# A change to a kernel

A Trainium2 kernel in Tile. Each change is traced through the code before it is run; then its result is given, and at the end why.

## The inputs

From the reference program:

~~~python
D_MODEL = 1024
BATCH = 1
SEQ = 1024
DEPTH = 2
GRID_W = 64
CTX_LEN = 256
NORM_EPS = 1e-6
NA_HEADS = 4
NA_HEAD_DIM = 64
NA_ROWS = 8
NA_COLS = 16
NA_QCOLS = 16
NA_KCOLS = NA_QCOLS + NA_COLS
NA_WIDTH = NA_HEADS * NA_HEAD_DIM
DF_HEADS = 4
DF_HEAD_DIM = 32
DF_WIDTH = DF_HEADS * 2 * DF_HEAD_DIM
DF_Q_BLOCK = 128
ROPE_BASE = 10000.0
SSM_HEADS = 8
SSM_HEAD_DIM = 64
SSM_D_INNER = SSM_HEADS * SSM_HEAD_DIM
SSM_GROUPS = 2
SSM_STATE = 128
SSM_CONV = 5
SSM_CHUNK = 128
SSM_CONV_DIM = SSM_D_INNER + 2 * SSM_GROUPS * SSM_STATE
D_MIX = NA_WIDTH + DF_WIDTH + SSM_D_INNER
IN_SPLITS = (NA_WIDTH, NA_WIDTH, NA_WIDTH, DF_WIDTH, DF_WIDTH, DF_WIDTH, SSM_D_INNER, SSM_CONV_DIM, 2 * SSM_HEADS)
IN_COLS = sum(IN_SPLITS)
D_FF = 2816
FFN_CONV = 3
kernel_name = 'hymba_style_na_diff_ssd_block'
~~~

The reference program's inputs, by name, type and shape:

~~~text
x: float32 [1, 1024, 1024]
c: float32 [1, 1024]
ctx: float32 [1, 256, 1024]
c_ctx: float32 [1024]
w_ada: float32 [2, 1024, 6144]
b_ada: float32 [2, 6144]
g_mix: float32 [2, 1024]
g_ffn: float32 [2, 1024]
w_in: float32 [2, 1024, 3088]
na_q_gain: float32 [2, 64]
na_k_gain: float32 [2, 64]
na_rpb: float32 [2, 4, 15, 31]
df_q_gain: float32 [2, 32]
df_k_gain: float32 [2, 32]
df_lambda: float32 [2, 4, 32]
df_subln: float32 [2, 64]
ssm_conv_w: float32 [2, 5, 1024]
ssm_conv_b: float32 [2, 1024]
ssm_dt_bias: float32 [2, 2, 8]
ssm_a_log: float32 [2, 2, 8]
ssm_d: float32 [2, 8]
ssm_norm: float32 [2, 512]
w_out: float32 [2, 1024, 1024]
ffn_w_up: float32 [2, 1024, 5632]
ffn_conv_w: float32 [2, 3, 2816]
ffn_conv_b: float32 [2, 2816]
ffn_w_down: float32 [2, 2816, 1024]
~~~

## The kernel

This version passes the check below. Parts that the changes do not touch are left out, as marked.

~~~python
from contextlib import ExitStack, contextmanager
import math
import numpy as np
import concourse.bass as bass
import concourse.tile as tile
from concourse import mybir
from concourse._compat import with_exitstack
F32 = mybir.dt.float32
F32R = mybir.dt.float32r
ACTF = mybir.ActivationFunctionType
ALU = mybir.AluOpType
AX = mybir.AxisListType
PSUM = bass.MemoryType.PSUM
DRAM = bass.MemoryType.DRAM
D = 1024
KT = 8
SEQ = 1024
CTX = 256
T = SEQ + CTX
NL = 2
GRID_W = 64
EPS = 1e-6
NF = 22
NBIG = -1e30
EB = 6
SR = 1.2
PA = 0
WB = 2
OORD = (4, 5, 6, 7, 2, 3, 0, 1)
XP = 0
NB = 12
XN = (0, 0)
PD = 0
DG = lambda b, qt, hh: True
MARK = lambda *a: None
V_CW = 0
V_CB = V_CW + 40
V_FW = V_CB + 8
V_FB = V_FW + 66
V_NAQ = V_FB + 22
V_NAK = V_NAQ + 1
V_DFQ = V_NAK + 1
V_DFK = V_DFQ + 1
V_SUB = V_DFK + 1
V_DSK = V_SUB + 1
V_SN = V_DSK + 4
V_LAM = V_SN + 4
V_DTB = V_LAM + 128
V_ALOG = V_DTB + 16
NV = V_ALOG + 16
C_ID = 0
C_ONE = 128
C_BD32 = 256
C_BD64 = 384
C_ROPE = 512
C_PI = 640
C_SI = 768
C_I16 = 896
C_S2 = 912
NCST = 914
C_SE = NCST
C_PE = NCST + 128
B_XBC = 0
B_Z = 8
B_DFQ = 12
B_DFK = 14
B_DFV = 16
B_NAQ = 18
B_NAK = 20
B_NAV = 22
@with_exitstack
def hybrid_kernel(ctx, tc, xin, cc, w_ada, bada, gmf, w_in, w_dt, w_out, w_up, w_dn, vec, cst, rope, nab, out):
    nc = tc.nc
    V, S, G, PE, SP = nc.vector, nc.scalar, nc.gpsimd, nc.tensor, nc.sync
    const = ctx.enter_context(tc.tile_pool(name="const", bufs=1))
# ... lines 76 to 80 left out
    def act(**kw):
        ins = S.activation(**kw)
        f = kw["func"]
        if f == ACTF.Silu:
            last_silu[0] = ins
            if last_exp[0] is not None:
                tc.add_manual_dep(ins.ins, last_exp[0].ins.name, nosync, reason="table")
        elif f in (ACTF.Exp, ACTF.Ln) and anchor[0] is not None:
            tc.add_manual_dep(ins.ins, anchor[0].ins.name, nosync, reason="table")
            cur_exp[0] = ins
        return ins
    def exp_tables():
        ins = S.preload_act_table_set("natural_log_exp_and_others")
        tc.add_manual_dep(ins.ins, last_silu[0].ins.name, nosync, reason="table")
        anchor[0] = ins
    def silu_tables():
        last_exp[0] = cur_exp[0]
    w_p = ctx.enter_context(tc.tile_pool(name="w", bufs=3))
    ps_p = ctx.enter_context(tc.tile_pool(name="ps", bufs=1, space=PSUM))
    mmx = [None, None]
    def open_mm(**bufs):
        if mmx[0] is not None:
            mmx[0].close()
        mmx[0] = ctx.enter_context(ExitStack())
        mmx[1] = mmx[0].enter_context(tc.tile_pool(name="mm", bufs=1, space=PSUM, reuse_waits="tile")), bufs
    open_mm(mm=3)
    dr = ctx.enter_context(tc.tile_pool(name="dr", bufs=1, space=DRAM))
    @contextmanager
    def prio(off):
        p0 = tc.cur_priority
        tc.cur_priority = p0 + off
        yield
        tc.cur_priority -= off
    def at_prio(gen, off):
        while True:
            with prio(off):
                if next(gen, "end") == "end":
                    return
            yield
    def phase(name, side="left"):
        return tc.tile_pool(name=name, bufs=1, side=side, reuse_waits="tile")
# ... lines 122 to 124 left out
    def bg_step():
        bg_due[0] += bg_rate[0]
        while bg_due[0] >= 1.0:
            bg_due[0] -= 1.0
            next(bg[0], None)
    def bg_finish():
        for _ in bg[0]:
            pass
    cs = const.tile([128, NCST], F32, name="cs")
    SP.dma_start(out=cs, in_=cst[:, 0:NCST])
    vc = const.tile([128, NL, NV], F32, name="vc")
    SP.dma_start(out=vc, in_=vec)
    ccs = const.tile([128, KT, 2], F32, name="ccs")
    SP.dma_start(out=ccs, in_=cc)
    bad = const.tile([128, NL, 48], F32, name="bad")
    SP.dma_start(out=bad, in_=bada)
    gm = const.tile([128, NL, 2, KT], F32, name="gm")
    SP.dma_start(out=gm, in_=gmf)
    epst = const.tile([128, 1], F32, name="epst")
    V.memset(epst, EPS)
    def C(off, n=128, p=128):
        return cs[0:p, off:off + n]
    def vcol(l, off, n=1):
        return vc[:, l, off:off + n]
    ident = C(C_ID)
    tri = const.tile([128, 2, 128], F32R, name="tri")
    sil = ccs
    act(out=sil, in_=ccs, func=ACTF.Silu)
    sil32 = const.tile([128, KT, 32], F32, name="sil32")
    V.memset(sil32, 0.0)
    V.tensor_copy(out=sil32[:, :, 0:2], in_=sil)
    mods = [const.tile([128, 6, KT, 2], F32, name=f"mods{l}") for l in range(NL)]
    amod = [const.tile([128, 2, KT, 2], F32, name=f"amod{l}") for l in range(NL)]
    ALLC = [(0, 512), (512, 512), (1024, 256)]
    MAINC = ALLC[:2]
    hH = [[None] * 3 for _ in range(KT)]
    hL = [[None] * 3 for _ in range(KT)]
    hp = [None, None]
    w_pre = []
    def open_h(nm):
        hp[0] = ExitStack()
        hp[1] = hp[0].enter_context(tc.tile_pool(name=nm, bufs=1, side="right", reuse_waits="tile"))
    def close_h():
        hp[0].close()
        if hxp[1] is not None:
            hxp[0].close()
            hxp[1] = None
    hxp = [None, None]
    def open_hx(nm):
        hxp[0] = ExitStack()
        hxp[1] = hxp[0].enter_context(tc.tile_pool(name=nm, bufs=1, side="right", reuse_waits="tile"))
        new_hx()
    def new_hx():
        for k in range(4, KT):
            hH[k][0] = hxp[1].tile([128, 512], F32R, tag=f"hxH{k}", name=f"hH{k}_0")
            hL[k][0] = hxp[1].tile([128, 512], F32R, tag=f"hxL{k}", name=f"hL{k}_0")
    def new_h(ci=None, y=False):
        h_p = hp[1]
        for i, (_, n) in enumerate(ALLC):
            if ci is None or ci == i:
                if i == 0 and hxp[1] is not None and not y:
                    new_hx()
                for k in range(KT if i or hxp[1] is None else 4):
                    hH[k][i] = h_p.tile([128, n], F32R, tag=f"hH{k}_{i}", name=f"hH{k}_{i}")
                    hL[k][i] = h_p.tile([128, n], F32R, tag=f"hL{k}_{i}", name=f"hL{k}_{i}")
    def hsl(hx, k, t0, n):
        ci = t0 // 512
        o = t0 - ALLC[ci][0]
        return hx[k][ci][:, o:o + n]
    def load_raw(src, pool=None, nb=4):
        w = (pool or w_p).tile([128, 1024], F32, tag="wr", name="wr", bufs=nb if pool else 2)
        SP.dma_start(out=w, in_=src)
        return w
    def load_w(src, eng=None):
        wr = load_raw(src)
        wh = w_p.tile([128, 1024], F32R, tag="wH", name="wH")
        wl = w_p.tile([128, 1024], F32R, tag="wL", name="wL")
        S.copy(out=wh, in_=wr)
        (eng or G).tensor_tensor(out=wl, in0=wr, in1=wh.bitcast(F32), op=ALU.subtract)
        return wh, wl
    def mmt(tag="mm"):
        return mmx[1][0].tile([128, 512], F32, tag=tag, name=tag, bufs=mmx[1][1][tag])
    def pst(tag, bufs):
        return ps_p.tile([128, 512], F32, tag=tag, name=tag, bufs=bufs)
    def split(out_h, out_l, src, eng=None):
        S.copy(out=out_h, in_=src)
        (eng or V).tensor_tensor(out=out_l, in0=src, in1=out_h.bitcast(F32), op=ALU.subtract)
    def ada_half(l, s, e, pool, nb=4):
        pa = mmt() if nb > 4 else pst("o", 1)
        ws = []
# ... lines 215 to 226 left out
    def ada_finish(l, s, k0, nk, pa, pool=None):
        pm = pa[:, 256:512] if nk == 2 else pst("t", 2)
        for k in range(nk):
            if k % 2 == 0:
                row = (pool or const).tile([128, 256], F32, tag="arow", name="arow", bufs=2 if pool else 1)
                V.tensor_copy(out=row, in_=pa[:, k * 128:k * 128 + 256])
            o = k % 2 * 128
            PE.matmul(pm[:, 2 * k:2 * k + 2], row[:, o:o + 128], C(C_S2, 2), start=True, stop=True)
        ks = slice(k0, k0 + nk)
        V.tensor_tensor(out=mods[l][:, s, ks], in0=pm[:, 0:2 * nk].rearrange("p (k r) -> p k r", r=2),
                        in1=bad[:, l, s * 8 + k0:s * 8 + k0 + nk].unsqueeze(2).to_broadcast([128, nk, 2]),
                        op=ALU.add)
        if s in (1, 4):
            i = 0 if s == 1 else 1
            V.scalar_tensor_tensor(out=amod[l][:, i, ks], in0=mods[l][:, s, ks], scalar=1.0,
                                   in1=gm[:, l, i, ks].unsqueeze(2).to_broadcast([128, nk, 2]),
                                   op0=ALU.add, op1=ALU.mult)
    def ada_stream(l, sections, pool):
        for s in sections:
            for e in range(2):
                yield from ada_half(l, s, e, pool)
    def ada_native(pool, todo):
        def loads(l, s, e):
            ws = []
            for j in range(4):
                w = pool.tile([128, 2, 256], F32, tag="wa", name="wa", bufs=WB)
                SP.dma_start(out=w, in_=w_ada[l, j * 256:(j + 1) * 256, s * 1024 + e * 256:s * 1024 + (e + 1) * 256]
                             .rearrange("(k p) c -> p k c", k=2))
                ws.append(w)
            return ws
        todo = [(l, s, e) for l, s in todo for e in range(4)]
        nxt = loads(*todo[0])
        for i, (l, s, e) in enumerate(todo):
            ws = nxt
            if i + 1 < len(todo):
                nxt = loads(*todo[i + 1])
            pa = mmt("ns")
            for k in range(KT):
                g = k % 4
                PE.matmul(pa[32 * g:32 * g + 32, 0:256], sil32[:, k], ws[k // 2][:, k % 2],
                          start=(k < 4), stop=(k >= 4))
            ada_finish(l, s, 2 * e, 2, pa)
            yield
    side = [iter(())]
    def side_step(n=1):
        for _ in range(n):
            next(side[0], None)
    def side_finish():
        for _ in side[0]:
            pass
    def norm_temps(pool):
        tl = lambda nm, n=512: pool.tile([128, n], F32, name=nm)
        return dict(acc=[tl(f"acc{i}", n) for i, (_, n) in enumerate(ALLC)], sq=[tl("sq0"), tl("sq1")],
                    rv=tl("rv"), nt=[tl(f"nt{i}") for i in range(4)])
    def norm_sq(tmp, ci, k, xv):
        n = ALLC[ci][1]
        acc = tmp["acc"][ci][:, :n]
        if k == 0:
            act(out=acc, in_=xv, func=ACTF.Square)
        else:
            sq = tmp["sq"][k % 2][:, :n]
            act(out=sq, in_=xv, func=ACTF.Square)
            V.tensor_tensor(out=acc, in0=acc, in1=sq, op=ALU.add)
    def norm_scale(tmp, ci):
        n = ALLC[ci][1]
        rs = tmp["acc"][ci][:, :n]
        pm = pst("t", 2)
        PE.matmul(pm[:, :n], C(C_ONE), rs, start=True, stop=True)
        rstd(rs, pm[:, :n], 1.0 / D, tmp["rv"][:, :n], tmp["sq"][0][:, :n])
        return rs
    def norm_apply(tmp, l, i, xt, ci, rs=None):
        c0, n = ALLC[ci]
        w = 1 if c0 >= SEQ else 0
        scaled = rs is not None
        if not scaled:
            rs = norm_scale(tmp, ci)
        new_h(ci)
        for k in range(KT):
            t = tmp["nt"][k % len(tmp["nt"])][:, :n]
            xv = xt[k][:, c0:c0 + n]
            if not scaled:
                V.tensor_tensor(out=t, in0=xv, in1=rs, op=ALU.mult)
                xv = t
            act(out=t, in_=xv, func=ACTF.Identity,
                scale=amod[l][:, i, k, w:w + 1], bias=mods[l][:, 3 * i, k, w:w + 1])
            oh, ol = hH[k][ci], hL[k][ci]
            V.tensor_copy(out=oh, in_=t)
            (G if k % 2 else V).tensor_tensor(out=ol, in0=t, in1=oh.bitcast(F32), op=ALU.subtract)
    def rstd(out, ps, scale, v, t=None, bias=epst):
        act(out=v, in_=ps, func=ACTF.Identity, scale=scale, bias=bias)
        act(out=out, in_=v, func=ACTF.Ln)
        act(out=out, in_=out, func=ACTF.Exp, scale=-0.5)
        if t is not None:
            act(out=t, in_=out, func=ACTF.Square)
            V.scalar_tensor_tensor(out=v, in0=t, scalar=-0.5, in1=v, op0=ALU.mult, op1=ALU.mult)
        else:
            V.scalar_tensor_tensor(out=v, in0=out, scalar=-0.5, in1=v, op0=ALU.mult, op1=ALU.mult)
            V.tensor_tensor(out=v, in0=v, in1=out, op=ALU.mult)
        V.scalar_tensor_tensor(out=out, in0=v, scalar=1.5, in1=out, op0=ALU.add, op1=ALU.mult)
    def proj_chunk(wh, wl, c0, n, evac, order=range(KT)):
        ps = mmt()
        for i, k in enumerate(order):
            ks = slice(k * 128, (k + 1) * 128)
            r = hsl(hH, k, c0, n)
            PE.matmul(ps[:, :n], wh[:, ks], r, start=(i == 0), stop=False)
            PE.matmul(ps[:, :n], wh[:, ks], hsl(hL, k, c0, n), start=False, stop=False)
            PE.matmul(ps[:, :n], wl[:, ks], r, start=False, stop=(i == KT - 1))
        evac(ps[:, :n], c0, n)
        bg_step()
    def proj(src, chunks, evac, order=range(KT)):
        wh, wl = load_w(src)
        for c0, n in chunks:
            proj_chunk(wh, wl, c0, n, evac, order)
    def proj_many(ws, chunks, evacs):
        for c0, n in chunks:
            for (wh, wl), ev in zip(ws, evacs):
                proj_chunk(wh, wl, c0, n, ev)
# ... lines 344 to 356 left out
    ud = [dr.tile([8, 128, T], F32, name=f"ud{l}") for l in range(NL)]
    zd = [dr.tile([4, 128, T], F32, name=f"zd{l}") for l in range(NL)]
    qkd = [dr.tile([2, 2, 2, 128, T], F32, name=f"qkd{l}") for l in range(NL)]
    nqd = [dr.tile([2, 2, 2, 128, T], F32, name=f"nqd{l}") for l in range(NL)]
    nvd = [dr.tile([T, 256], F32, name=f"nvd{l}") for l in range(NL)]
    ydd = [dr.tile([8, 2, 128, T], F32, name=f"ydd{l}") for l in range(NL)]
    xtd = [dr.tile([10, 128, 512], F32, name=f"xtd{l}") for l in range(NL)]
    std = [dr.tile([10, 128, 512], F32, name=f"std{l}") for l in range(NL)]
    pvd = [dr.tile([2, 10, 128, 512], F32, name=f"pvd{l}") for l in range(NL)]
    xd = dr.tile([KT, 128, SEQ], F32, name="xd")
    def dfproj(l, dfv, qchunks, lam, gq, gnq, sub, lam_init):
        NT = 10
        with phase(f"dp_{l}", "right") as p:
            MARK(nc, f'dfproj{l}')
            rp = p.tile([128, 2, SEQ], F32, name="rp")
            SP.dma_start(out=rp, in_=rope)
            lv = vc[:, l, V_LAM:V_LAM + 128].rearrange("p (a d) -> p a d", a=4)
            lp = p.tile([128, 2, 32], F32, name="lp")
            V.tensor_tensor(out=lp, in0=lv[:, 0::2], in1=lv[:, 1::2], op=ALU.mult)
            ls = p.tile([128, 2], F32, name="ls")
            V.tensor_reduce(out=ls, in_=lp, axis=AX.X, op=ALU.add)
            le = p.tile([128, 2], F32, name="le")
            act(out=le, in_=ls, func=ACTF.Exp)
            V.tensor_tensor(out=lam, in0=le[:, 0:1], in1=le[:, 1:2], op=ALU.subtract)
            V.tensor_scalar(out=lam, in0=lam, scalar1=lam_init, scalar2=-1.0, op0=ALU.add, op1=ALU.mult)
            V.tensor_scalar(out=gq, in0=vcol(l, V_DFQ), scalar1=32 ** -0.5, scalar2=None, op0=ALU.mult)
            V.tensor_scalar(out=gnq, in0=vcol(l, V_NAQ), scalar1=0.125, scalar2=None, op0=ALU.mult)
            V.tensor_scalar(out=sub, in0=vcol(l, V_SUB), scalar1=1.0 - lam_init, scalar2=None, op0=ALU.mult)
            def dfqk(iq, b):
                gain = gq if iq == 0 else vcol(l, V_DFK)
                def ev(ps, c0, n):
                    tl = lambda nm, bufs=2, dt=F32: p.tile([128, 512], dt, tag=nm, name=nm, bufs=bufs)[:, :n]
                    oh, ol = tl("qoh", 2, F32R), tl("qol", 2, F32R)
                    qs, sq, rs, qn = tl("qs"), ol.bitcast(F32), tl("qrs"), tl("qn")
                    act(out=sq, in_=ps, func=ACTF.Square)
                    pm = pst("t", 2)[:, :n]
                    PE.matmul(pm, C(C_BD32), sq, start=True, stop=True)
                    rstd(rs, pm, 1.0 / 32, oh.bitcast(F32), sq)
                    V.scalar_tensor_tensor(out=qn, in0=ps, scalar=gain, in1=rs, op0=ALU.mult, op1=ALU.mult)
                    if c0 < SEQ:
                        pr = pst("t", 2)[:, :n]
                        PE.matmul(pr, C(C_ROPE), qn, start=True, stop=True)
                        G.tensor_tensor(out=qn, in0=qn, in1=rp[:, 0, c0:c0 + n], op=ALU.mult)
                        V.tensor_tensor(out=qs, in0=pr, in1=rp[:, 1, c0:c0 + n], op=ALU.mult)
                        V.tensor_tensor(out=qn, in0=qn, in1=qs, op=ALU.add)
                    split(oh, ol, qn)
                    SP.dma_start(out=qkd[l][iq, b, 0, :, c0:c0 + n], in_=oh.bitcast(F32))
                    SP.dma_start(out=qkd[l][iq, b, 1, :, c0:c0 + n], in_=ol.bitcast(F32))
                proj(w_in[l, (B_DFQ, B_DFK)[iq] + b], ALLC if iq else qchunks, ev)
            for b in range(2):
                for iq in (1, 0):
                    dfqk(iq, b)
            def evv(ps, t):
                S.copy(out=dfv[:, t, :], in_=ps)
            proj_tm([w_in[l, B_DFV], w_in[l, B_DFV + 1]], range(NT), evv)
    def mixer(l):
        full = l == 0
        qchunks = ALLC if full else MAINC
        NT = 10
        ph = ExitStack()
        keep = ph.enter_context(phase(f"keep{l}"))
        dts = keep.tile([128, NT, 16], F32, name="dts")
        lah = keep.tile([128, 2, NT, 16], F32R, name="lah")
        ecs = keep.tile([128, NT, 16], F32, name="ecs")
        lam = keep.tile([128, 1], F32, name="lam")
        gq = keep.tile([128, 1], F32, name="gq")
        gnq = keep.tile([128, 1], F32, name="gnq")
        sub = keep.tile([128, 1], F32, name="sub")
        lam_init = 0.8 - 0.6 * math.exp(-0.3 * l)
        asx = ExitStack()
        with phase(f"m1_{l}") as p:
            pads = []
            for i in range(2):
                pd = p.tile([128, 1288], F32, name=f"pad{i}")
# ... lines 431 to 433 left out
            def xbc_ev(b):
                pd = pads[b % 2]
                def ev(ps, c0, n):
                    o = 2 + c0 if c0 < SEQ else 1030
                    S.copy(out=pd[:, o:o + n], in_=ps)
                return ev
            def xbc_conv(b):
                pd = pads[b % 2]
                a = p.tile([128, 1284], F32, tag="cacc", name="cacc", bufs=2)
                cw = V_CW + 5 * b
                W = 1284 if full or b < 6 else SEQ
# ... lines 445 to 465 left out
        exp_tables()
        da = ExitStack()
        dfv = da.enter_context(phase(f"dfv{l}")).tile([128, NT, 256], F32, name="dfv")
        with phase(f"sw{l}") as sp:
          dte = sp.tile([128, NT, 16], F32, name="dte")
          tot = sp.tile([128, NT, 16], F32, name="tot")
          with phase(f"dtp{l}") as p:
            MARK(nc, f'dt{l}')
            wdr = p.tile([128, KT, 16], F32, name="wdr")
            SP.dma_start(out=wdr, in_=w_dt[l].rearrange("p (k c) -> p k c", k=KT))
            wdt = p.tile([128, KT, 32], F32R, name="wdt")
            V.tensor_copy(out=wdt[:, :, 0:16], in_=wdr)
            V.tensor_tensor(out=wdt[:, :, 16:32], in0=wdr, in1=wdt[:, :, 0:16].bitcast(F32), op=ALU.subtract)
            dt32 = p.tile([32, T], F32, name="dt32")
# ... lines 480 to 489 left out
            sm = lambda nm: p.tile([128, NT, 16], F32, name=nm)
# ... lines 491 to 507 left out
            ea = p.tile([128, 16], F32, name="ea")
# ... lines 509 to 527 left out
          if True:
# ... lines 529 to 533 left out
            def zblk(b):
                def ev(ps, c0, n):
                    z = p.tile([128, 512], F32, tag="z", name="z", bufs=2)
                    act(out=z[:, :n], in_=ps, func=ACTF.Silu)
                    SP.dma_start(out=zd[l][b, :, c0:c0 + n], in_=z[:, :n])
                proj(w_in[l, B_Z + b], qchunks, ev)
# ... lines 540 to 550 left out
        np_ = npx.enter_context(phase(f"np_{l}", "right"))
        def naqk(iq, b):
            gain = gnq if iq == 0 else vcol(l, V_NAK)
            def ev(ps, c0, n):
                tl = lambda nm, dt=F32, bufs=2: np_.tile([128, 512], dt, tag=nm, name=nm, bufs=bufs)[:, :n]
                qs, ol = tl("aqs"), tl("aqsq", F32R)
                sq = ol.bitcast(F32)
                act(out=sq, in_=ps, func=ACTF.Square)
                pm = pst("t", 2)[:, :n]
                PE.matmul(pm, C(C_BD64), sq, start=True, stop=True)
                oh = tl("aoh", F32R)
                rstd(sq, pm, 1.0 / 64, oh.bitcast(F32))
                V.scalar_tensor_tensor(out=qs, in0=ps, scalar=gain, in1=sq, op0=ALU.mult, op1=ALU.mult)
                if iq == 0 and c0 < SEQ:
                    ohv = oh.rearrange("p (j r c) -> p r j c", j=4, r=8)
                    olv = ol.rearrange("p (j r c) -> p r j c", j=4, r=8)
                    qv = qs.rearrange("p (r j c) -> p r j c", j=4, r=8)
                else:
                    ohv, olv, qv = oh, ol, qs
                S.copy(out=ohv, in_=qv)
                G.tensor_tensor(out=olv, in0=qv, in1=ohv.bitcast(F32), op=ALU.subtract)
                SP.dma_start(out=nqd[l][iq, b, 0, :, c0:c0 + n], in_=oh.bitcast(F32))
                SP.dma_start(out=nqd[l][iq, b, 1, :, c0:c0 + n], in_=ol.bitcast(F32))
            proj(w_in[l, (B_NAQ, B_NAK)[iq] + b], ALLC if iq else qchunks, ev)
# ... lines 575 to 578 left out
        bg_finish()
        sd.close()
        npx.close()
        nvx = ExitStack()
        nv_p = nvx.enter_context(phase(f"nv_{l}", "right"))
        p = da.enter_context(phase(f"da_{l}"))
        def df_stream():
            ks = {}
# ... lines 587 to 591 left out
            def load_k(b):
                t = (p if b == 0 else ksp[0]).tile([128, 4, T], F32R, tag="ks", name="ks")
                for j in range(4):
                    SP.dma_start(out=t[32 * j:32 * j + 32].bitcast(F32),
                                 in_=qkd[l][1, b, j // 2].rearrange("(m d) t -> d m t", m=4))
                ks[b] = t
            def load_q(b, qt):
                t = p.tile([128, 4, 128], F32R, tag="qst", name="qst", bufs=2)
                for j in range(4):
                    SP.dma_start(out=t[32 * j:32 * j + 32].bitcast(F32),
                                 in_=qkd[l][0, b, j % 2, :, qt * 128:qt * 128 + 128]
                                 .rearrange("(m d) t -> d m t", m=4))
                qst[b, qt] = t
            def keys(qt):
                k0, nk = (0, T) if qt < 8 else (SEQ, CTX)
                return k0, nk, [(c, min(512, nk - c)) for c in range(0, nk, 512)]
            def scores(b, qt, hh):
# ... lines 609 to 614 left out
                sums = p.tile([128, 2], F32, tag="sums", name="sums", bufs=4)
                for m in range(2):
                    mi = hh * 2 + m
                    e = p.tile([128, T], F32, tag="e", name="e", bufs=EB)
                    mx = p.tile([128, 4], F32, tag="mx", name="mx", bufs=4)
# ... lines 620 to 624 left out
                    nm = p.tile([128, 1], F32, tag="nm", name="nm", bufs=4)
# ... lines 626 to 628 left out
                rho = p.tile([128, 1], F32, tag="rho", name="rho", bufs=4)
                V.reciprocal(out=rho, in_=sums[:, 1:2])
                V.scalar_tensor_tensor(out=rho, in0=rho, scalar=sums[:, 0:1], in1=lam,
                                       op0=ALU.mult, op1=ALU.mult)
                if hh == 0 and qt % 4 == 0:
                    dgs[b, qt // 4] = p.tile([128, 8], F32, tag="dg", name="dg", bufs=2)
                u = qt % 4 * 2 + hh
                V.scalar_tensor_tensor(out=dgs[b, qt // 4][:, u:u + 1], in0=sums[:, 0:1], scalar=64 * EPS, in1=sums[:, 0:1],
                                       op0=ALU.mult, op1=ALU.mult)
                if DG(b, qt, hh):
                    G.tensor_scalar(out=es[1][:, 0:nk], in0=es[1][:, 0:nk], scalar1=rho, scalar2=1.0,
                                    op0=ALU.mult, op1=ALU.mult)
# ... lines 641 to 645 left out
            def turn(b, qt, hh):
                k0, nk, kch = keys(qt)
                e0 = held[b, qt, hh]
                ac = []
                for c, n in kch:
                    at = p.tile([128, n], F32, tag=f"at{n}", name="at", bufs=n // 128)
                    tp = pst("t", 2)
                    for i in range(n // 128):
                        PE.transpose(tp[:, i * 128:(i + 1) * 128], e0[:, c + i * 128:c + (i + 1) * 128], ident)
                    S.copy(out=at[:, :n], in_=tp[:, :n])
                    ac.append(at)
                held[b, qt, hh] = ac
            def values(b, qt):
# ... lines 659 to 676 left out
                tl = lambda nm, dt=F32: p.tile([128, 512], dt, tag=nm, name=nm, bufs=1)[:, :n]
                sq, oh = tl("dsq"), tl("doh", F32R)
                act(out=sq, in_=pv, func=ACTF.Square)
                pm = pst("t", 2)[:, :n]
                PE.matmul(pm, C(C_BD64), sq, start=True, stop=False)
                for i in range(gn):
                    for hh in range(2):
                        PE.matmul(pm[64 * hh:64 * hh + 64, i * 128:(i + 1) * 128],
                                  dgs[b, qt // 4][:, 2 * i + hh:2 * i + hh + 1].to_broadcast([128, 64]), ident,
                                  start=False, stop=(i == gn - 1))
                rstd(sq, pm, 1.0 / 64, oh.bitcast(F32), bias=0.0)
                V.scalar_tensor_tensor(out=sq, in0=pv, scalar=sub, in1=sq, op0=ALU.mult, op1=ALU.mult)
                split(oh, sq, sq, G)
                SP.dma_start(out=ydd[l][2 + b, 0, :, c0:c0 + n], in_=oh.bitcast(F32))
                SP.dma_start(out=ydd[l][2 + b, 1, :, c0:c0 + n], in_=sq)
            for i in range(len(units) + 1):
                if i < len(units):
# ... lines 694 to 704 left out
        def evn(ps, t):
            nv = nv_p.tile([128, 256], F32, tag="nv", name="nv", bufs=2)
            S.copy(out=nv, in_=ps)
            SP.dma_start(out=nvd[l][t * 128:(t + 1) * 128, :], in_=nv)
# ... lines 709 to 716 left out
        for k in range(4, 8):
            for e in range(2):
                SP.dma_start(out=(hH, hL)[e][k][0].bitcast(F32), in_=ydd[l][k, e, :, 0:512])
        with phase(f"tn{l}", "right") as p2:
# ... lines 721 to 725 left out
            for i in range(total + 2):
                for j, (g, n) in enumerate(streams):
                    while done[j] * total <= i * n and done[j] <= n:
                        done[j] += 1
                        if next(g, "end") == "end":
# ... lines 731 to 737 left out
    def v8(a):
        return a.rearrange("p (h d) -> p h d", h=8)
    def bc8(a, c, d):
        return a[:, c, 8 * d:8 * d + 8].unsqueeze(2).to_broadcast([128, 8, 64])
    def ssd_states(l, p, dte, tot, full):
        order = [8, 9] + list(range(8))
        prev = None
        for i, c in enumerate(order):
            ux = p.tile([128, 6, 128], F32, tag="ux", name="ux", bufs=2)
            SP.dma_start(out=ux, in_=ud[l][0:6, :, c * 128:(c + 1) * 128].rearrange("b p t -> p b t"))
            xt = p.tile([128, 512], F32, tag="xt", name="xt", bufs=2)
            bt = p.tile([128, 256], F32, tag="bt", name="bt", bufs=2)
# ... lines 750 to 759 left out
            for d in range(2):
                if (d == 0 and c == 7) or (d == 1 and c == 0):
                    continue
                xw = p.tile([128, 512], F32, tag="xw", name="xw", bufs=2)
# ... lines 764 to 768 left out
                if d == 1:
                    sb = p.tile([128, 512], F32, tag="sb", name="sb", bufs=2)
                    S.copy(out=sb, in_=st)
                    SP.dma_start(out=std[l][c], in_=sb)
                else:
                    nxt = p.tile([128, 512], F32, tag="pf", name="pf", bufs=2)
# ... lines 775 to 783 left out
        for c in range(9, 0, -1):
            sb = p.tile([128, 512], F32, tag="sb", name="sb", bufs=2)
            SP.dma_start(out=sb, in_=std[l][c])
            if prev is not None:
                nxt = p.tile([128, 512], F32, tag="pf", name="pf", bufs=2)
# ... lines 789 to 795 left out
    def ssd_out(l, p, c, dts, lah, ecs):
        def v4(a):
            return a.rearrange("p (h d) -> p h d", h=4)
# ... lines 799 to 804 left out
        ux = p.tile([128, 8, 128], F32, tag="ux", name="ux", bufs=2)
        SP.dma_start(out=ux, in_=ud[l][:, :, t0:t0 + 128].rearrange("b p t -> p b t"))
        xt = p.tile([128, 512], F32, tag="xt", name="xt", bufs=1)
        SP.dma_start(out=xt, in_=xtd[l][c])
        pv = {}
        for d in dirs:
            pv[d] = p.tile([128, 512], F32, tag=f"pv{d}", name="pv", bufs=1)
            SP.dma_start(out=pv[d], in_=pvd[l][d, c])
        xd = []
        for d in range(2):
            t = p.tile([128, 512], F32, tag=f"xd{d}", name="xd", bufs=1)
# ... lines 816 to 821 left out
        for nm, mk in (("cbu", C_PI), ("cbl", C_SI)):
            t = p.tile([128, 2, 128], F32, tag=nm, name=nm, bufs=1)
# ... lines 824 to 827 left out
        for d in dirs:
# ... lines 829 to 832 left out
            yo = p.tile([128, 512], F32, tag=f"yo{d}", name="yo", bufs=1)
# ... lines 834 to 838 left out
        def decay(g):
            pd = pst("s", 2)
            i = 0
            for d, mk in ((0, C_PI), (1, C_SI)):
                for e in range(2):
                    mf = p.tile([128, 4, 128], F32R, tag="mf", name="mf", bufs=3)
# ... lines 845 to 850 left out
            mm_ = p.tile([128, 2, 4, 128], F32, tag="M", name="M", bufs=2)
# ... lines 852 to 856 left out
        py = [None]
        def out_pair(g):
            if g == 0:
                py[0] = pst("o", 1)
            for q in (2 * g, 2 * g + 1):
                PE.matmul(py[0][:, q * 128:(q + 1) * 128], offs[0][:, q * 128:(q + 1) * 128], ident,
                          start=True, stop=False)
                for d in range(2):
                    for e in range(2):
                        h = 2 * q + e
                        PE.matmul(py[0][64 * e:64 * e + 64, q * 128:(q + 1) * 128], xd[d][:, h * 64:(h + 1) * 64],
                                  Ms[g][:, d, h % 4], start=False, stop=(d == 1))
# ... lines 869 to 875 left out
        py = py[0]
        y = p.tile([128, 4, 128], F32, tag="y", name="y", bufs=1)
        zt = p.tile([128, 4, 128], F32, tag="zt", name="zt", bufs=1)
        SP.dma_start(out=zt, in_=zd[l][:, :, t0:t0 + 128].rearrange("b p t -> p b t"))
# ... lines 880 to 882 left out
        V.tensor_tensor(out=y, in0=y, in1=zt, op=ALU.mult)
        act(out=zt, in_=y, func=ACTF.Square)
        pm = pst("s", 2)
        rs = p.tile([128, 128], F32, tag="yrs", name="yrs", bufs=1)
        V.tensor_reduce(out=rs, in_=zt.rearrange("p q i -> p i q"), axis=AX.X, op=ALU.add)
        PE.matmul(pm[:, 0:128], C(C_ONE), rs, start=True, stop=True)
        rv = p.tile([128, 128], F32, tag="yrv", name="yrv", bufs=1)
# ... lines 890 to 893 left out
        oh = zt.bitcast(F32R)
        S.copy(out=oh, in_=y)
        G.tensor_tensor(out=y, in0=y, in1=zt, op=ALU.subtract)
        for e, t in enumerate((zt, y)):
            SP.dma_start(out=ydd[l][4:8, e, :, t0:t0 + 128].rearrange("b p t -> p b t"), in_=t)
    def ssd_all(l, p, dts, lah, ecs, full):
        n = 10 if full else 8
        gs = [ssd_out(l, p, c, dts, lah, ecs) for c in range(n)]
# ... lines 902 to 913 left out
    KCOL = [0, 8, 24, 32]
    def natt(l, p, full):
        units = [(b, t, e) for b in range(2) for t in range(10 if full else 8) for e in range(2)]
        kv = {}
        qs = {}
        held = {}
        yt = {}
        def load_kv(b):
            vw = p.tile([128, 4, 4, 128], F32, tag="vw", name="vw")
# ... lines 923 to 927 left out
            vx = p.tile([128, 2, 128], F32, tag="vx", name="vx")
            SP.dma_start(out=vx, in_=nvd[l][SEQ:T, b * 128:(b + 1) * 128].rearrange("(t p) d -> p t d", p=128))
            kst = []
            for e in range(2):
                kk = p.tile([128, T], F32R, tag=f"nk{e}", name="nk")
# ... lines 933 to 937 left out
        def load_q(b, g):
            c0, gw = (g * 512, 512) if g < 2 else (SEQ, CTX)
            qst = []
            for e in range(2):
                qk = w_p.tile([128, 2, 512], F32R, tag=("wH", "wL")[e], name="nqs")
                for i in range(2):
                    for j in range(2):
                        SP.dma_start(out=qk[64 * j:64 * j + 64, i, 0:gw].bitcast(F32),
                                     in_=nqd[l][0, b, i ^ j, 64 * e:64 * e + 64, c0:c0 + gw])
                qst.append(qk)
            qs[b, g] = qst
        def scores(b, t, e):
# ... lines 950 to 959 left out
            sb = p.tile([128, 640], F32, tag="nsb", name="nsb", bufs=3)
            mx = p.tile([128, 2], F32, tag="nmx", name="nmx", bufs=4)
            if loc:
                bt = p.tile([128, 384], F32, tag="nbt", name="nbt", bufs=3)
# ... lines 964 to 978 left out
            nm = p.tile([128, 1], F32, tag="nnm", name="nnm", bufs=4)
            V.tensor_reduce(out=nm, in_=mx[:, 0 if loc else 1:2], axis=AX.X, op=ALU.max, negate=True)
            sm = p.tile([128, 1], F32, tag="nsm", name="nsm", bufs=4)
# ... lines 982 to 986 left out
        def turn(b, t, e):
            nk = 640 if t < 8 else 256
            sb = held[b, t, e]
            pt = p.tile([128, 640], F32, tag="npt", name="npt", bufs=3)
            for c in range(0, nk, 512):
                n = min(512, nk - c)
                tp = mmt("nt")
                for i in range(n // 128):
                    PE.transpose(tp[:, i * 128:(i + 1) * 128], sb[:, c + i * 128:c + (i + 1) * 128], ident)
                S.copy(out=pt[:, c:c + n], in_=tp[:, :n])
            held[b, t, e] = pt
        def values(b, t):
# ... lines 999 to 1001 left out
            if qi == 0:
                yt[b, g] = (p.tile([128, 512], F32R, tag="nyh", name="nyh"),
                            p.tile([128, 512], F32, tag="nyl", name="nyl"))
# ... lines 1005 to 1028 left out
        def finish(b, t, e):
            turn(b, t, e)
            if e:
                values(b, t)
# ... lines 1033 to 1041 left out
    def ffn(l, xt):
# ... lines 1043 to 1045 left out
        with phase(f"ffn{l}") as p:
            pads = [p.tile([128, 1284], F32, name=f"fpad{i}") for i in range(2)]
# ... lines 1048 to 1050 left out
            W = 1282 if full else 1024
            def gate_ev(f):
                pad = pads[f % 2]
                def ev(ps, c0, n):
                    o = 1 + c0 if c0 < SEQ else 1027
                    S.copy(out=pad[:, o:o + n], in_=ps)
                return ev
            def up(f, gate_done=False):
# ... lines 1059 to 1061 left out
                a = p.tile([128, 1282], F32, tag="fa", name="fa", bufs=1)
# ... lines 1063 to 1069 left out
                gh = p.tile([128, T], F32R, tag="gh", name="gh", bufs=3)
                gl = p.tile([128, T], F32R, tag="gl", name="gl", bufs=3)
                def evv(ps, c0, n):
                    o = c0 if c0 < SEQ else 1026
                    t = a[:, o:o + n]
                    V.tensor_tensor(out=t, in0=t, in1=ps, op=ALU.mult)
                    S.copy(out=gh[:, c0:c0 + n], in_=t)
                    G.tensor_tensor(out=gl[:, c0:c0 + n], in0=t, in1=gh[:, c0:c0 + n].bitcast(F32),
                                    op=ALU.subtract)
                proj(w_up[l, 2 * f + 1], chunks, evv)
                return gh, gl
            def down(f0, hid, fin):
                tmp = None
                if fin and not last:
                    e0 = p.tile([128, T], F32R, tag="gh", name="gh", bufs=3).bitcast(F32)
                    e1 = p.tile([128, T], F32R, tag="gl", name="gl", bufs=3).bitcast(F32)
                    fa = p.tile([128, 1282], F32, tag="fa", name="fa", bufs=1)
# ... lines 1087 to 1127 left out
    def outproj(l, xt, tmp):
        chunks = ALLC if l == 0 else MAINC
        for ci, (c0, n) in enumerate(chunks):
            w = 1 if c0 >= SEQ else 0
            new_h(ci, True)
            for k in OORD:
                if k >= 4 and ci == 0:
# ... lines 1135 to 1140 left out
                def ev(ps, c0, n, o=o, xv=xv):
                    V.scalar_tensor_tensor(out=xv, in0=ps, scalar=mods[l][:, 2, o, w:w + 1], in1=xv,
                                           op0=ALU.mult, op1=ALU.add)
# ... lines 1144 to 1148 left out
    with phase("n0") as p:
        x0 = [p.tile([128, T], F32, name=f"x0_{k}") for k in range(KT)]
        tmp = norm_temps(p)
        trs = p.tile([128, 2, 128], F32, name="trs")
        SP.dma_start(out=trs, in_=cst[:, NCST:].rearrange("p (a b) -> p a b", a=2))
        S.copy(out=tri, in_=trs)
# ... lines 1155 to 1179 left out
        for ci in range(1, 3):
# ... lines 1181 to 1185 left out
    for l in range(NL):
        mixer(l)
        with phase(f"x{l}") as xp:
            xt = [xp.tile([128, T], F32, name=f"xt{l}_{k}") for k in range(KT)]
# ... lines 1190 to 1197 left out
_INS = ['xin', 'cc', 'w_ada', 'bada', 'gmf', 'w_in', 'w_dt', 'w_out', 'w_up', 'w_dn', 'vec', 'cst', 'rope', 'nab']
_OUTS = [((1024, 1024), 'float32')]
def _consts():
# ... lines 1201 to 1203 left out
    c[:, C_ID:C_ID + 128] = np.eye(128, dtype=f)
    c[:, C_ONE:C_ONE + 128] = 1.0
    c[:, C_BD32:C_BD32 + 128] = (i[:, None] // 32 == i[None, :] // 32)
    c[:, C_BD64:C_BD64 + 128] = (i[:, None] // 64 == i[None, :] // 64)
# ... lines 1208 to 1224 left out
    rope = np.ascontiguousarray(np.tile(tab.transpose(2, 0, 1), (4, 1, 1)))
# ... lines 1226 to 1236 left out
    rs = np.clip(r - wr // 2, 0, rows - wr)
    ws = np.clip(qc - 8, 0, GRID_W - 16)
    ok = (kr >= rs) & (kr < rs + wr) & (kc >= ws) & (kc < ws + 16)
    dr = np.clip(kr - r + 7, 0, 14)
# ... lines 1241 to 1252 left out
    def blocks(w):
        n = w.shape[-1] // 128
        return w.reshape(NL, KT, 128, n, 128).transpose(0, 3, 2, 1, 4).reshape(NL, n, 128, 1024)
    def vblocks(w):
        return w.reshape(NL, 2, 4, 128, 256).transpose(0, 1, 3, 2, 4).reshape(NL, 2, 128, 1024)
# ... lines 1258 to 1283 left out
    ok, dr, dc = _na_index()
    a['nab'] = np.where(ok, g['na_rpb'][:, :, dr, dc], f(NBIG))
    return a
def kernel(**inputs):
# ... lines 1288 to 1293 left out
    for name in _INS:
        a = np.ascontiguousarray(lay[name])
        arrays[f"in_{name}_dram"] = a
        args.append(nc.dram_tensor(f"in_{name}_dram", a.shape, mybir.dt.from_np(a.dtype), kind="ExternalInput").ap())
    for i, (shape, dtype) in enumerate(_OUTS):
        dt = mybir.dt.from_np(np.dtype(dtype))
        args.append(nc.dram_tensor(f"out_{i}_dram", shape, dt, kind="ExternalOutput").ap())
# ... lines 1301 to 1305 left out
~~~

## The check

Each version is built for the chip and then run in the instruction-level simulator with its race detector on. The run must end, and the outputs must be finite and agree with the reference within bounds. A version can fail by a data race, a semaphore race, a deadlock, NaN or inf, wrong values, a read of memory that it has not written, or a refusal by the build. The simulator fills memory that was never written with NaN and refuses most reads of bytes that still belong to an earlier tile. Tile gives a tile its slot at its first write; tiles of one tag take their slots in the order in which the code first writes them, while other ready work may be reordered; a deadlock over slots is found when the kernel is built. The race detector takes semaphore waits and drains, with what follows from them, as order. Queue order serves between TensorE's matmuls and transposes, except in the row-tile case below; on another engine it does not order a compute instruction's write after an earlier compute instruction's read, whatever the distance. It also counts as data races, when nothing orders them, two engines on one PSUM bank and 32-partition quadrant, reads included; two matmuls from different row tiles of one tiling mode into one bank and quadrant; and two Pool instructions in which different Q7 cores both read or both write the same 16 partitions, the cores being counted from each operand's start partition. A wait on an engine's compute instruction covers its earlier compute instructions. Most reads of SBUF or PSUM bytes last written under another tensor's name are refused, padding included.

## Change 1, to the kernel above

~~~diff
--- before.py
+++ after.py
@@ -25,8 +25,9 @@
 EB = 6
 SR = 1.2
 PA = 0
-WB = 2
-OORD = (4, 5, 6, 7, 2, 3, 0, 1)
+OORD = (6, 7, 4, 5, 2, 3, 0, 1)
+HX = 6
+HI = 0.6
 XP = 0
 NB = 12
 XN = (0, 0)
@@ -50,14 +51,15 @@
 NV = V_ALOG + 16
 C_ID = 0
 C_ONE = 128
-C_BD32 = 256
-C_BD64 = 384
-C_ROPE = 512
-C_PI = 640
-C_SI = 768
-C_I16 = 896
-C_S2 = 912
-NCST = 914
+C_E = 256
+C_S32 = 384
+C_S64 = 416
+C_ROPE = 448
+C_PI = 576
+C_SI = 704
+C_I16 = 832
+C_S2 = 848
+NCST = 850
 C_SE = NCST
 C_PE = NCST + 128
 B_XBC = 0
@@ -175,7 +177,7 @@
         hxp[1] = hxp[0].enter_context(tc.tile_pool(name=nm, bufs=1, side="right", reuse_waits="tile"))
         new_hx()
     def new_hx():
-        for k in range(4, KT):
+        for k in range(HX, KT):
             hH[k][0] = hxp[1].tile([128, 512], F32R, tag=f"hxH{k}", name=f"hH{k}_0")
             hL[k][0] = hxp[1].tile([128, 512], F32R, tag=f"hxL{k}", name=f"hL{k}_0")
     def new_h(ci=None, y=False):
@@ -184,7 +186,7 @@
             if ci is None or ci == i:
                 if i == 0 and hxp[1] is not None and not y:
                     new_hx()
-                for k in range(KT if i or hxp[1] is None else 4):
+                for k in range(KT if i or hxp[1] is None else HX):
                     hH[k][i] = h_p.tile([128, n], F32R, tag=f"hH{k}_{i}", name=f"hH{k}_{i}")
                     hL[k][i] = h_p.tile([128, n], F32R, tag=f"hL{k}_{i}", name=f"hL{k}_{i}")
     def hsl(hx, k, t0, n):
@@ -248,10 +250,10 @@
     def ada_native(pool, todo):
         def loads(l, s, e):
             ws = []
-            for j in range(4):
-                w = pool.tile([128, 2, 256], F32, tag="wa", name="wa", bufs=WB)
-                SP.dma_start(out=w, in_=w_ada[l, j * 256:(j + 1) * 256, s * 1024 + e * 256:s * 1024 + (e + 1) * 256]
-                             .rearrange("(k p) c -> p k c", k=2))
+            for j in range(2):
+                w = pool.tile([128, 4, 256], F32, tag="wa", name="wa", bufs=2)
+                SP.dma_start(out=w, in_=w_ada[l, j * 512:(j + 1) * 512, s * 1024 + e * 256:s * 1024 + (e + 1) * 256]
+                             .rearrange("(k p) c -> p k c", k=4))
                 ws.append(w)
             return ws
         todo = [(l, s, e) for l, s in todo for e in range(4)]
@@ -263,7 +265,7 @@
             pa = mmt("ns")
             for k in range(KT):
                 g = k % 4
-                PE.matmul(pa[32 * g:32 * g + 32, 0:256], sil32[:, k], ws[k // 2][:, k % 2],
+                PE.matmul(pa[32 * g:32 * g + 32, 0:256], sil32[:, k], ws[k // 4][:, k % 4],
                           start=(k < 4), stop=(k >= 4))
             ada_finish(l, s, 2 * e, 2, pa)
             yield
@@ -287,13 +289,30 @@
             sq = tmp["sq"][k % 2][:, :n]
             act(out=sq, in_=xv, func=ACTF.Square)
             V.tensor_tensor(out=acc, in0=acc, in1=sq, op=ALU.add)
+    def sum_rstd(sq, n, sel, scale, tmp, rb, more=None, bias=None):
+        pc = pst("t", 2)
+        ng = n // 128
+        for g in range(ng):
+            gp = slice(32 * g, 32 * g + 32)
+            PE.matmul(pc[gp, 0:128], C(sel, 32), sq[:, g * 128:(g + 1) * 128], start=True, stop=(more is None))
+        if more is not None:
+            for g in range(ng):
+                more(pc[32 * g:32 * g + 32, 0:128], g)
+        m = 32 * ng
+        rs = tmp[0:m, 0:128]
+        rstd(rs, pc[0:m, 0:128], scale, tmp[0:m, 128:256], tmp[0:m, 256:384], bias if bias == 0.0 else epst[0:m])
+        nb = {C_ONE: 1, C_S64: 2, C_S32: 4}[sel]
+        rd = rsd[rsi[0]]
+        rsi[0] += 1
+        SP.dma_start(out=rd[0:nb * ng], in_=rs[0:m:32 // nb, :])
+        for i in range(nb):
+            w = 128 // nb
+            src = rd[0:nb * ng].rearrange("(g i) t -> i g t", i=nb)[i:i + 1].to_broadcast([w, ng, 128])
+            SP.dma_start(out=rb[w * i:w * (i + 1)].rearrange("p (g t) -> p g t", g=ng), in_=src)
+        return rb
     def norm_scale(tmp, ci):
         n = ALLC[ci][1]
-        rs = tmp["acc"][ci][:, :n]
-        pm = pst("t", 2)
-        PE.matmul(pm[:, :n], C(C_ONE), rs, start=True, stop=True)
-        rstd(rs, pm[:, :n], 1.0 / D, tmp["rv"][:, :n], tmp["sq"][0][:, :n])
-        return rs
+        return sum_rstd(tmp["acc"][ci], n, C_ONE, 1.0 / D, tmp["rv"], tmp["acc"][ci][:, :n])
     def norm_apply(tmp, l, i, xt, ci, rs=None):
         c0, n = ALLC[ci]
         w = 1 if c0 >= SEQ else 0
@@ -364,6 +383,8 @@
     std = [dr.tile([10, 128, 512], F32, name=f"std{l}") for l in range(NL)]
     pvd = [dr.tile([2, 10, 128, 512], F32, name=f"pvd{l}") for l in range(NL)]
     xd = dr.tile([KT, 128, SEQ], F32, name="xd")
+    rsd = dr.tile([80, 16, 128], F32, name="rsd")
+    rsi = [0]
     def dfproj(l, dfv, qchunks, lam, gq, gnq, sub, lam_init):
         NT = 10
         with phase(f"dp_{l}", "right") as p:
@@ -387,12 +408,11 @@
                 def ev(ps, c0, n):
                     tl = lambda nm, bufs=2, dt=F32: p.tile([128, 512], dt, tag=nm, name=nm, bufs=bufs)[:, :n]
                     oh, ol = tl("qoh", 2, F32R), tl("qol", 2, F32R)
-                    qs, sq, rs, qn = tl("qs"), ol.bitcast(F32), tl("qrs"), tl("qn")
+                    qs, sq, qn = tl("qs"), ol.bitcast(F32), tl("qn")
                     act(out=sq, in_=ps, func=ACTF.Square)
-                    pm = pst("t", 2)[:, :n]
-                    PE.matmul(pm, C(C_BD32), sq, start=True, stop=True)
-                    rstd(rs, pm, 1.0 / 32, oh.bitcast(F32), sq)
-                    V.scalar_tensor_tensor(out=qn, in0=ps, scalar=gain, in1=rs, op0=ALU.mult, op1=ALU.mult)
+                    rs = sum_rstd(sq, n, C_S32, 1.0 / 32, p.tile([128, 384], F32, tag="qrs", name="qrs", bufs=2), sq)
+                    act(out=qn, in_=ps, func=ACTF.Identity, scale=gain)
+                    V.tensor_tensor(out=qn, in0=qn, in1=rs, op=ALU.mult)
                     if c0 < SEQ:
                         pr = pst("t", 2)[:, :n]
                         PE.matmul(pr, C(C_ROPE), qn, start=True, stop=True)
@@ -415,9 +435,6 @@
         NT = 10
         ph = ExitStack()
         keep = ph.enter_context(phase(f"keep{l}"))
-        dts = keep.tile([128, NT, 16], F32, name="dts")
-        lah = keep.tile([128, 2, NT, 16], F32R, name="lah")
-        ecs = keep.tile([128, NT, 16], F32, name="ecs")
         lam = keep.tile([128, 1], F32, name="lam")
         gq = keep.tile([128, 1], F32, name="gq")
         gnq = keep.tile([128, 1], F32, name="gnq")
@@ -466,6 +483,11 @@
         exp_tables()
         da = ExitStack()
         dfv = da.enter_context(phase(f"dfv{l}")).tile([128, NT, 256], F32, name="dfv")
+        dk = ExitStack()
+        dkp = dk.enter_context(phase(f"dk{l}"))
+        dts = dkp.tile([128, NT, 16], F32, name="dts")
+        lah = dkp.tile([128, 2, NT, 16], F32R, name="lah")
+        ecs = dkp.tile([128, NT, 16], F32, name="ecs")
         with phase(f"sw{l}") as sp:
           dte = sp.tile([128, NT, 16], F32, name="dte")
           tot = sp.tile([128, NT, 16], F32, name="tot")
@@ -556,11 +578,10 @@
                 qs, ol = tl("aqs"), tl("aqsq", F32R)
                 sq = ol.bitcast(F32)
                 act(out=sq, in_=ps, func=ACTF.Square)
-                pm = pst("t", 2)[:, :n]
-                PE.matmul(pm, C(C_BD64), sq, start=True, stop=True)
                 oh = tl("aoh", F32R)
-                rstd(sq, pm, 1.0 / 64, oh.bitcast(F32))
-                V.scalar_tensor_tensor(out=qs, in0=ps, scalar=gain, in1=sq, op0=ALU.mult, op1=ALU.mult)
+                rs = sum_rstd(sq, n, C_S64, 1.0 / 64, np_.tile([128, 384], F32, tag="ars", name="ars", bufs=2), sq)
+                act(out=qs, in_=ps, func=ACTF.Identity, scale=gain)
+                V.tensor_tensor(out=qs, in0=qs, in1=rs, op=ALU.mult)
                 if iq == 0 and c0 < SEQ:
                     ohv = oh.rearrange("p (j r c) -> p r j c", j=4, r=8)
                     olv = ol.rearrange("p (j r c) -> p r j c", j=4, r=8)
@@ -578,6 +599,7 @@
             naqk(0, b)
         bg_finish()
         sd.close()
+        dk.close()
         npx.close()
         nvx = ExitStack()
         nv_p = nvx.enter_context(phase(f"nv_{l}", "right"))
@@ -631,9 +653,10 @@
                 V.scalar_tensor_tensor(out=rho, in0=rho, scalar=sums[:, 0:1], in1=lam,
                                        op0=ALU.mult, op1=ALU.mult)
                 if hh == 0 and qt % 4 == 0:
-                    dgs[b, qt // 4] = p.tile([128, 8], F32, tag="dg", name="dg", bufs=2)
-                u = qt % 4 * 2 + hh
-                V.scalar_tensor_tensor(out=dgs[b, qt // 4][:, u:u + 1], in0=sums[:, 0:1], scalar=64 * EPS, in1=sums[:, 0:1],
+                    dgs[b, qt // 4] = p.tile([128, 128], F32, tag="dg", name="dg", bufs=2)
+                u = (qt % 4 * 2 + hh) * 16
+                s0 = sums[:, 0:1].to_broadcast([128, 16])
+                V.scalar_tensor_tensor(out=dgs[b, qt // 4][:, u:u + 16], in0=s0, scalar=64 * EPS, in1=s0,
                                        op0=ALU.mult, op1=ALU.mult)
                 if DG(b, qt, hh):
                     G.tensor_scalar(out=es[1][:, 0:nk], in0=es[1][:, 0:nk], scalar1=rho, scalar2=1.0,
@@ -677,15 +700,11 @@
                 tl = lambda nm, dt=F32: p.tile([128, 512], dt, tag=nm, name=nm, bufs=1)[:, :n]
                 sq, oh = tl("dsq"), tl("doh", F32R)
                 act(out=sq, in_=pv, func=ACTF.Square)
-                pm = pst("t", 2)[:, :n]
-                PE.matmul(pm, C(C_BD64), sq, start=True, stop=False)
-                for i in range(gn):
-                    for hh in range(2):
-                        PE.matmul(pm[64 * hh:64 * hh + 64, i * 128:(i + 1) * 128],
-                                  dgs[b, qt // 4][:, 2 * i + hh:2 * i + hh + 1].to_broadcast([128, 64]), ident,
-                                  start=False, stop=(i == gn - 1))
-                rstd(sq, pm, 1.0 / 64, oh.bitcast(F32), bias=0.0)
-                V.scalar_tensor_tensor(out=sq, in0=pv, scalar=sub, in1=sq, op0=ALU.mult, op1=ALU.mult)
+                def eps_term(out, g):
+                    PE.matmul(out, dgs[b, qt // 4][:, 32 * g:32 * g + 32], ident, start=False, stop=True)
+                rs = sum_rstd(sq, n, C_S64, 1.0 / 64, p.tile([128, 384], F32, tag="drs", name="drs"), sq, eps_term, 0.0)
+                act(out=oh.bitcast(F32), in_=pv, func=ACTF.Identity, scale=sub)
+                V.tensor_tensor(out=sq, in0=oh.bitcast(F32), in1=rs, op=ALU.mult)
                 split(oh, sq, sq, G)
                 SP.dma_start(out=ydd[l][2 + b, 0, :, c0:c0 + n], in_=oh.bitcast(F32))
                 SP.dma_start(out=ydd[l][2 + b, 1, :, c0:c0 + n], in_=sq)
@@ -714,9 +733,6 @@
         MARK(nc, f'tail{l}')
         todo = [(0, 5), (1, 0), (1, 1)] if full else [(1, 2), (1, 3), (1, 4), (1, 5)]
         open_hx(f"hx{l + 1}")
-        for k in range(4, 8):
-            for e in range(2):
-                SP.dma_start(out=(hH, hL)[e][k][0].bitcast(F32), in_=ydd[l][k, e, :, 0:512])
         with phase(f"tn{l}", "right") as p2:
             nu = 40 if full else 32
             ksp[0] = p2
@@ -724,6 +740,10 @@
             total = max(n for _, n in streams)
             done = [0] * len(streams)
             for i in range(total + 2):
+                if i == int(HI * total):
+                    for k in range(HX, KT):
+                        for e in range(2):
+                            SP.dma_start(out=(hH, hL)[e][k][0].bitcast(F32), in_=ydd[l][k, e, :, 0:512])
                 for j, (g, n) in enumerate(streams):
                     while done[j] * total <= i * n and done[j] <= n:
                         done[j] += 1
@@ -1131,7 +1151,7 @@
             w = 1 if c0 >= SEQ else 0
             new_h(ci, True)
             for k in OORD:
-                if k >= 4 and ci == 0:
+                if k >= HX and ci == 0:
                     continue
                 for e in range(2):
                     SP.dma_start(out=(hH, hL)[e][k][ci].bitcast(F32), in_=ydd[l][k, e, :, c0:c0 + n])
@@ -1203,8 +1223,10 @@
     i = np.arange(128)
     c[:, C_ID:C_ID + 128] = np.eye(128, dtype=f)
     c[:, C_ONE:C_ONE + 128] = 1.0
-    c[:, C_BD32:C_BD32 + 128] = (i[:, None] // 32 == i[None, :] // 32)
-    c[:, C_BD64:C_BD64 + 128] = (i[:, None] // 64 == i[None, :] // 64)
+    r = np.arange(32)
+    c[:, C_E:C_E + 128] = (i[:, None] % 32 == i[None, :] // 32 * 8)
+    c[:, C_S32:C_S32 + 32] = (i[:, None] // 32 == r[None, :] // 8)
+    c[:, C_S64:C_S64 + 32] = (i[:, None] // 64 == r[None, :] // 16)
     for m in range(128):
         b, a, s, j = m // 32, (m % 32) // 16, (m % 16) // 8, m % 8
         k = b * 32 + a * 16 + (1 - s) * 8 + j
~~~

### Trace

1. Hunks in order.
- `WB` removed; `OORD` reordered; `HX = 6`, `HI = 0.6`.
- Constants: `C_BD32`, `C_BD64` replaced by `C_E`, `C_S32`, `C_S64`; `NCST` 914 → 850.
- `new_hx`, `new_h`: hx pool holds k = 6, 7; h pool holds k = 0..5 of chunk 0.
- `ada_native`: two `wa` tiles of [128, 4, 256], bufs 2; index `ws[k // 4][:, k % 4]`.
- New `sum_rstd`: PSUM tag `t`, column-tile matmuls, `rstd` on m partitions, DRAM round trip through `rsd`, broadcast into `rb`.
- `norm_scale` calls it with `rb` = `acc`.
- `rsd` [80, 16, 128] and `rsi` created after `xd`.
- `dfqk`, `naqk`: `sum_rstd` into `sq` (bytes of `ol`); tags `qrs`, `ars`; ScalarE Identity, then VectorE multiply.
- `dts`, `lah`, `ecs` move to pool `dk`, closed after `sd.close()`.
- `dg` grows to [128, 128].
- df `values`: `eps_term`, tag `drs`, `oh` as scratch.
- hx loads move into the stream loop at `i == int(HI * total)`.
- `outproj` skip uses `HX`; `_consts` builds the selectors.

2. Do the constants overlap? `C_E` 256..383, `C_S32` 384..415, `C_S64` 416..447, `C_ROPE` 448..575, `C_PI` 576, `C_SI` 704, `C_I16` 832..847, `C_S2` 848..849, end 850. The ranges are disjoint. In `C_S32` column r sums partition block r // 8; in `C_S64` block r // 16.

3. Can `wa` with 2 slots deadlock? `nxt = loads(*todo[i + 1])` is written before the matmuls on `ws`. Trip 0 holds both slots; the trip-1 tiles take theirs at first write, after the eight trip-0 matmuls release them, and those matmuls need only trip-0 data and the `ns` bank. Bytes: before 2 × 2 KiB, now 2 × 4 KiB. Row j·512 + kk·128 + p matches k = 4j + kk. `start=(k < 4)` still opens each quadrant once. No cycle shows.

4. PSUM flags in `sum_rstd`, n = 512: g = 0..3 write `pc[32g:32g+32, 0:128]`, each `start=True`. The Trainium skill, "PSUM — Partial Sum Buffer", states that a first matmul clears the bits of the bank only on the quadrants it writes, and that groups in different quadrants are independent. `eps_term` then adds with `start=False` on the same quadrant and columns, whose bits are set. All matmuls have K = 128, so they are column tiles and not row tiles. For n = 256, ng = 2, m = 64, and `rstd` reads only `pc[0:64, 0:128]`, all written.

5. Is the eps term in the right row? `out[r, t] = dgs[t, 32g + r]`. Column u = (qt%4·2 + hh)·16 puts g = qt % 4 and r // 16 = hh, the same half that `C_S64` selects. For qt 8, 9 columns 0..63 are written and g = 0, 1 reads 0..63. The values match the old loop.

6. Row arithmetic of the round trip. `C_S32`: nb = 4, step 8, partitions 0, 8, …, 120 give 16 rows, row index 4g + i, matching `(g i)`. `C_S64`: step 16, 8 rows. `C_ONE`: step 32, partitions 0, 32, 64, 96, 4 rows. `rb[w*i : w*(i+1)]` gets block i, token g·128 + t. Every row read was written by the first DMA, and Tile orders the read after it on the tile `rsd`. The source broadcast has step 0, which the Trainium skill, "DMA: Bandwidth & Descriptors", allows for a source; each destination element is named once. The partition step lies in dim 0, where that page puts the partition; whether a step of 8, 16 or 32 partitions is accepted for a DMA the Trainium skill does not say. This stays open as a possible refusal.

7. Does `rsi` stay under 80? Layer 0: `dfqk` 2 × (3 + 3) = 12, `naqk` 12, df `values` 2 × 3 = 6. Layer 1: 10, 10, 4. Sum 54. Norms: 3 initial, 3 before ffn 0, 3 before mixer 1, 2 before ffn 1, perhaps 2 final: at most 13. About 67 slots, each used once.

8. Overwriting `sq` or `acc` by the broadcast. The matmuls read `sq`; the DMA write depends on `rs`, produced through `pc` after those matmuls, and Tile also tracks the write after read on the same tile. Later `split(oh, ol, qn)` writes `ol` after `V.tensor_tensor(..., in1=rs)` read it: in `dfqk` both on tile `qol`, in `naqk` GpSimd after VectorE, tracked. In `norm_scale`, `tmp["rv"]` has 512 columns, 384 used. The scratch `rv` is shared by chunks; the next `rstd` waits for the outgoing DMA.

9. Operands. `rstd` has `out`, `v`, `t` as column ranges of one tile, all starting at partition 0, so no quadrant split between SBUF inputs. `epst[0:m]` matches m; `bias == 0.0` with `None` is false. Only ScalarE reads `pc`. `ps` was read by ScalarE and VectorE, now by ScalarE twice; `scale=gain` is a [128, 1] SBUF pointer. `act(out=oh.bitcast(F32), ...)` repeats the role of `v` in the old `rstd`, and `split` rewrites `oh` as F32R afterwards. `ol` feeds DMAs only.

10. Pool `dk`. Left side order: `dfv`, `dk`, `sw`, …, `sd`. Closing order is `sd.close()`, `dk.close()`, and `dfv` stays, so the nesting holds if `sd` opens after `dk`. `bg_finish()` precedes the close, so the background stream has traced its reads of `dts`, `lah`, `ecs`. Where `sd` opens and whether `ssd_all` is that stream lies in left-out lines; the old hx loads of `ydd[l][4:8]` right after `open_hx` require it to have been traced by then.

11. hx loads. `int(0.6 * total)` lies inside `range(total + 2)`, so k = 6, 7 are loaded once. `outproj` skips exactly `k >= HX and ci == 0`; `new_h(ci, True)` makes k = 0..5 in the h pool and the loop loads 4, 5, 2, 3, 0, 1. Every k has a writer. No wait is lost: the `ydd` dependency travels with the DMA.

12. Space. Per partition: `cs` −256 B; `qrs` 4096 → 3072; `ars` +3072; `drs` +1536; `dg` 64 → 1024; `wa` +4096; hx −8192; h pool +8192 once hx is open; `keep` −2560, freed before the tail. In the tail, if h is closed: −8192 − 2560 − 256 + 4096 + 1536 + 960 is negative. In `np_`, growth is about 2.8 KiB while `dk` is live. In `outproj`/`ffn` the h and hx sum is unchanged. The totals cannot be formed from printed lines.

13. Slot pressure. The `mm` bank is held until the Identity read, which no longer waits on `rs` by data. Broadcast DMAs sit on the SP queue among weight loads and wait on compute; Tile presumably assigns one global order, so a cycle through these DMAs would likely need a slot, and `qol`, `aqsq`, `t`, `drs` are each released by instructions that need nothing from a later tile of the tag.

14. Weighing. No fault is certain on the printed lines. Possible ones, by order met: a build refusal of the partition-stepped source or of space in `np_`; then a race on the round trip. The riskiest new access is `SP.dma_start(out=rd[0:nb * ng], in_=rs[0:m:32 // nb, :])` with its read-back; `rd = rsd[rsi[0]]` with `rsi[0] += 1` gives each call fresh rows, all written before the broadcast reads them. The version is expected to pass.

Verdict before the run: it passes the check (chance of passing: 66 in 100).

### Result

The version passed the check.

## Why change 1 passed

A near version failed with a data race:

~~~text
PsumBankConflict: PSUM bank conflict (core 0): PE WRITE(t_189) and the earlier PE WRITE(t_189) both use PSUM bank 1, partitions 0-31, and nothing orders them: the earlier instruction is PE instruction #13 and engine PE is only synchronized with PE instructions through #6. PSUM collision: two Tensor Engine matmuls from different row tiles (stationary operands at SBUF partitions 0 and 32, tiling mode 32x128) write the same PSUM bank quadrant (partitions 0-127 and 0-127) without ordering. The PE array runs different row tiles of one tiling mode concurrently; on trn2 this is NRT error 1004 (PSUM_COLLISION) at 4 or more fp32 columns per matmul and silently wrong sums at 1-2 columns.
[cut]
~~~

From that version to this one (the hunks that bear on the fault; 5 others are left out):

~~~diff
--- before.py
+++ after.py
@@ -302,12 +302,16 @@
         rs = tmp[0:m, 0:128]
         rstd(rs, pc[0:m, 0:128], scale, tmp[0:m, 128:256], tmp[0:m, 256:384], bias if bias == 0.0 else epst[0:m])
-        pb = pst("t", 2)
-        for g in range(ng):
-            gp = slice(32 * g, 32 * g + 32)
-            PE.matmul(pb[:, g * 128:(g + 1) * 128], cs[gp, C_E:C_E + 128], rs[gp, :], start=True, stop=True)
-        return pb[:, :n]
+        nb = {C_ONE: 1, C_S64: 2, C_S32: 4}[sel]
+        rd = rsd[rsi[0]]
+        rsi[0] += 1
+        SP.dma_start(out=rd[0:nb * ng], in_=rs[0:m:32 // nb, :])
+        for i in range(nb):
+            w = 128 // nb
+            src = rd[0:nb * ng].rearrange("(g i) t -> i g t", i=nb)[i:i + 1].to_broadcast([w, ng, 128])
+            SP.dma_start(out=rb[w * i:w * (i + 1)].rearrange("p (g t) -> p g t", g=ng), in_=src)
+        return rb
     def norm_scale(tmp, ci):
         n = ALLC[ci][1]
-        return sum_rstd(tmp["acc"][ci], n, C_ONE, 1.0 / D, tmp["rv"])
+        return sum_rstd(tmp["acc"][ci], n, C_ONE, 1.0 / D, tmp["rv"], tmp["acc"][ci][:, :n])
     def norm_apply(tmp, l, i, xt, ci, rs=None):
         c0, n = ALLC[ci]
~~~

The weak place is the end of `sum_rstd`, where `rs`, held as up to four 32-partition groups, is spread back over 128 partitions.

The near version did it with `PE.matmul(pb[:, g * 128:(g + 1) * 128], cs[gp, C_E:C_E + 128], rs[gp, :], ...)`. The operands start at partition 32g with K = 32, so each g is another row tile, and all write partitions 0-127 of the one bank `pb`. The message names stationary operands at partitions 0 and 32 in mode 32x128, which fits g = 0 and g = 1; `t_189` is likely `pb`. The rule stands in the message and in the Trainium skill, "PSUM — Partial Sum Buffer", which agree: different row tiles of one tiling mode may not write one bank and quadrant unordered, even at disjoint columns. With 128 columns per matmul, that is error 1004.

The passing version removes `pb`. `SP.dma_start(out=rd[0:nb * ng], in_=rs[0:m:32 // nb, :])` and the broadcast reads go through DRAM, with `rsi[0] += 1` giving each call fresh rows, all written before they are read. The matmuls that remain in `sum_rstd` write `pc[gp, 0:128]` from operands spanning partitions 0-127: column tiles in separate quadrants, for which TensorE queue order serves. The partition-stepped DMA source on a chip: not run.

The trace in hindsight. Step 4 decided it: "All matmuls have K = 128, so they are column tiles and not row tiles" closes exactly the hazard that the near version hit; steps 6 and 8 checked the round trip that replaced it, and step 6 left the partition step of its source open. Step 9 is false in "`ol` feeds DMAs only": through `sq = ol.bitcast(F32)` the tile is also read by the `sum_rstd` matmuls and by `V.tensor_tensor(..., in1=rs)`. The result settles, for build and simulator only, the partition steps 8, 16, 32, the space in `np_`, the 80 entries of `rsd` and the nesting of `dk`. Steps 7, 10 and 12 rested on left-out lines; "one global order" in step 13 was a guess about the builder.

To carry over. When a change adds several matmuls into one PSUM tile, check the start partition, K and tiling mode of each: outputs in different quadrants from 128-partition operands are column tiles and may share a bank, while operands starting at different multiples of 32 in one tiling mode are row tiles and may not write one bank and quadrant unordered.
